# A change to a kernel

A Trainium2 kernel in raw Bass. Each change is traced through the code before it is run; then its result is given, and at the end why.

## The inputs

From the reference program:

~~~python
D_MODEL = 2048
BATCH = 1
SEQ = 256
DEPTH = 2
D_MIX = D_MODEL
EPS = 1e-6
SWA_HEAD_DIM = 64
SWA_HEADS = D_MIX // 2 // SWA_HEAD_DIM
SWA_KV_HEADS = 4
SWA_GROUP = SWA_HEADS // SWA_KV_HEADS
SWA_WIDTH = SWA_HEADS * SWA_HEAD_DIM
SWA_KV_WIDTH = SWA_KV_HEADS * SWA_HEAD_DIM
WINDOW = 128
ROT_DIM = SWA_HEAD_DIM // 4
ROPE_THETA = 500000.0
SG_WIDTH = D_MIX // 4
SG_GROUPS = 8
SG_GROUP_DIM = SG_WIDTH // SG_GROUPS
SG_CHUNK = 128
GLA_HEADS = 4
GLA_WIDTH = D_MIX // 4
GLA_DV = GLA_WIDTH // GLA_HEADS
GLA_DK = GLA_DV // 2
GLA_KEY_WIDTH = GLA_HEADS * GLA_DK
GLA_GATE_RANK = 16
GLA_GATE_TAU = 16.0
GLA_CHUNK = 64
IN_SIZES = (SWA_WIDTH, SWA_KV_WIDTH, SWA_KV_WIDTH,
            SG_WIDTH, SG_WIDTH,
            GLA_KEY_WIDTH, GLA_KEY_WIDTH, GLA_WIDTH,
            GLA_GATE_RANK,
            D_MIX)
IN_PROJ_WIDTH = SWA_WIDTH + 2 * SWA_KV_WIDTH + 2 * SG_WIDTH + 2 * GLA_KEY_WIDTH + GLA_WIDTH + GLA_GATE_RANK + D_MIX
CHUNK = 64
Q_BLOCK = 128
HA = 8
HB = 4
def setup_inputs(seed=0):
    out = dict(first_inputs(seed))
    for name, value in second_inputs(seed + 1).items():
        if name != "x":
            out[name + "_2"] = value
    return out
def setup_inputs(seed=0):
    import zlib
    import numpy as np
    out = dict(_drawn_inputs(seed))
    spreads = {}
    factors = {'swa_sinks': 7.861,
     'sg_ln_g': 6.328,
     'sg_ln_b': 8.0,
     'gla_b_gate': 3.141,
     'gla_norm_g': 2.973,
     'attn_norm_2': 3.655,
     'q_a_norm_2': 8.0,
     'kv_a_norm_2': 8.0,
     'lambda_q1_2': 7.929,
     'lambda_q2_2': 3.064,
     'lambda_k2_2': 3.648,
     'diff_subln_2': 5.616,
     'rel_bias_2': 7.268,
     'final_norm_2': 2.797}
    for name, (base, spread) in spreads.items():
        noise = np.random.default_rng([zlib.crc32(name.encode()), seed]).standard_normal(out[name].shape)
        drawn = base * np.exp(spread * noise) if base else spread * noise
        out[name] = __import__('jax').numpy.asarray(drawn.astype(out[name].dtype))
    for name, factor in factors.items():
        out[name] = (out[name] * factor).astype(out[name].dtype)
    return out
~~~

## The kernel

This version passes the check below. Parts that the changes do not touch are left out, as marked.

~~~python
from contextlib import ExitStack
import math
import numpy as np
import concourse.bass as bass
from concourse import mybir
F32 = mybir.dt.float32
F32R = mybir.dt.float32r
I32 = mybir.dt.int32
ACT = mybir.ActivationFunctionType
ALU = mybir.AluOpType
AX = mybir.AxisListType
P = 128
TOK = 2
D = 2048
KC = D // P
DEPTH = 2
# ... lines 17 to 20 left out
AHEAD = 2
TAIL = 4
GROUP = 1024
COLS = 512
LINE = 512
HD = 64
QH, KVH = 16, 4
C_Q, C_K, C_V, C_SU, C_SV, C_CQ, C_CK, C_CV, C_CG, C_Z = 0, 1024, 1280, 1536, 2048, 2560, 2816, 3072, 3584, 3600
# ... lines 29 to 33 left out
C_CQ2, C_CKV, C_KR, C_QB, C_KB, C_VB, C_QC, C_KC, C_VC = 0, 384, 512, 576, 1088, 1600, 2112, 2624, 3136
# ... lines 35 to 86 left out
class Tally:
    def __init__(self):
        self.n = {}
    def __call__(self, sem, by=1):
        self.n[sem.name] = self.n.get(sem.name, 0) + by
        return self.n[sem.name]
    def so_far(self, sem):
        return self.n.get(sem.name, 0)
# ... lines 95 to 124 left out
class Job:
    def __init__(self, name, w, chunks, ncols, width, lhs, col0=0, lhs0=0, evac="act", swept=False,
                 pinned=False, tail=0, paired=False):
        self.name, self.w, self.chunks, self.width, self.lhs = name, w, chunks, width, lhs
        self.kind = name.rstrip("01")
        self.layer = int(name[len(self.kind)])
        self.tiles = ncols // width
        self.col0, self.lhs0, self.evac, self.swept, self.pinned = col0, lhs0, evac, swept, pinned
        self.turns = self.tiles - pinned
        self.tail, self.paired = tail, paired
        per = per_group(width)
        self.groups = [(k, min(per, chunks - k)) for k in range(0, chunks, per)]
    def steps(self):
        tiles, groups = range(self.tiles), range(len(self.groups))
# ... lines 139 to 144 left out
def build(nc, io):
    ctx = ExitStack()
    with ctx:
        cursor = [(nc.sbuf_base + 63) // 64 * 64]
        made = {}
        def at(name, shape, dt, offset):
            made[name] = nc.alloc_sbuf_tensor_at(name, shape, dt, offset=offset)
            return made[name]
        def words(shape):
            return int(np.prod(shape[1:]))
        def sb(name, shape, dt=F32):
# ... lines 156 to 158 left out
        class Area:
            def __init__(self, start):
                self.start = self.end = start
# ... lines 162 to 173 left out
        stat = sb("stat", [P, 64])
# ... lines 175 to 177 left out
        smax = sb("smax", [P, 4, 4])
        ssum = sb("ssum", [P, 4, 4])
        sden = sb("sden", [P, 4, 4])
        srec = sb("srec", [P, 4, 4])
# ... lines 182 to 196 left out
        A1 = Area(work_at)
        proj = A1("proj", [P, TOK, W1])
        sinks = A1("sinks", [P, DEPTH, QH])
# ... lines 200 to 205 left out
        sgwT = at("sgwT", [P, SGG, P], F32, A1.end)
        glx = A1("glx", [P, 2, 2 * P])
        glb = A1("glb", [P, 2, 2 * P])
        keys2 = [v[:].rearrange("p k n -> p (k n)") for v in (glx, glb)]
        rotation_tmp = [v[:, i, 0:(QH + KVH) * HALF] for v in (glx, glb) for i in range(2)]
        A1g = Area(A1.end)
        probs = A1("probs", [P, 2, COLS + 8])
        probsT = A1("probsT", [P, 2, COLS])
        gle = A1g("gle", [P, 2, 2, 2 * P])
# ... lines 215 to 221 stand in the diff
        qlev = A1k("qlev", [P, 2, 2, 2, P])
        klev = A1k("klev", [P, 2, 2, 2 * P])
        pairs = A1k("pairs", [P, 3, COLS])
        cgT = pairs[0:RANK, 2, 0:2 * P]
        probs_more = A1("probs_more", [P, COLS + 8])
        xn = proj[:, :, C_Z:C_Z + D]
        gate_row = proj[:, :, D:D + GROUP]
        gp = [proj[:, i // 2, D + i % 2 * COLS:D + (i % 2 + 1) * COLS] for i in range(4)]
        gate_out = nc.dram_tensor("gate_out", (DEPTH, D), F32, kind="Internal").ap()
# ... lines 231 to 233 left out
        A2 = Area(work_at)
        proj2 = A2("proj2", [P, TOK, W2])
        qm = A2("qm", [P, TOK, HA * (NOPE + ROPE)])
        y_mla = qm[:, :, 0:HA * VA]
        kv_at = A2.end
        kv = A2("kv", [P, TOK, HA * (NOPE + VA)])
        probs2 = A2("probs2", [P, 2, COLS])
        q_rope = at("q_rope", [P, TOK, HA, ROPE], F32, A2.end - 4 * 2 * COLS)
        probs2T = A2("probs2T", [P, 2, COLS])
        k_rope = at("k_rope", [P, TOK, 2, ROPE], F32, A2.end - 4 * 2 * COLS)
# ... lines 244 to 250 stand in the diff
        lam4 = A2k("lam4", [P, 4, HD])
        lamt = A2k("lamt", [P, 2, HD])
        A2q = Area(A2.end)
        cT_hi = A2q("cT_hi", [P, 4, 2 * P], F32R)
        cT_lo = A2q("cT_lo", [P, 4, 2 * P], F32R)
        qaT = A2("qaT", [P, HA, 2 * P])
# ... lines 257 to 259 left out
        dtmp = A2v("dtmp", [P, 2, P])
# ... lines 261 to 269 left out
        for area, end in ((A1, nc.sbuf_usable_end), (A2, nc.sbuf_usable_end), (A2m, nc.sbuf_usable_end),
                          (A1k, A1.end), (A2v, kv_at + 4 * 2 * HA * (NOPE + VA))):
            assert area.end <= end, (area.start, area.end, end)
        ps = ctx.enter_context(nc.psum_tensor("ps", [P, 8, COLS], F32))
        def sem(name):
            return ctx.enter_context(nc.semaphore(name))
        raw_landed = [sem(f"raw_landed{i}") for i in range(RAW_SLOTS)]
        class S:
# ... lines 278 to 290 left out
            act_bank_filled = sem("act_bank_filled")
            act_bank_drained = sem("act_bank_drained")
            dve_bank_filled = sem("dve_bank_filled")
            dve_bank_drained = sem("dve_bank_drained")
            act_step = sem("act_step")
            dve_step = sem("dve_step")
# ... lines 297 to 303 left out
            neg_max_ready = sem("neg_max_ready")
            probs_ready = sem("probs_ready")
# ... lines 306 to 333 left out
            late_ready = sem("late_ready")
            v_ready = sem("v_ready")
            spatial_masked = sem("spatial_masked")
            gate_ready = sem("gate_ready")
# ... lines 338 to 346 stand in the diff
        loads = []
        group_at = []
        multiplied_of = {}
        mods_at = {}
# ... lines 351 to 358 left out
        def plan(*parts, mods=()):
# ... lines 360 to 370 left out
            for step, (_, _, times) in enumerate(steps):
# ... lines 372 to 375 left out
                while loaded <= min(step + AHEAD, len(steps) - 1):
                    job, q, _ = steps[loaded]
# ... lines 378 to 394 left out
        def product(name, lhs, **how):
            _, _, _, chunks, col0, ncols, width = shapes[name]
# ... lines 397 to 448 left out
        def ahead(jobs_):
            groups = list(each_group(jobs_))
            upto = 0
            for q, group in enumerate(groups):
                end = min(q + AHEAD + 1, len(groups))
# ... lines 454 to 463 left out
        class Walk:
            def __init__(self, *steps):
                self.steps, self.at = steps, 0
# ... lines 467 to 471 left out
            def spread(self, first, last, mixer, slots):
                self.upto(first)
                for share in shares(slots):
                    self.upto(first + int((last - first) * share))
                    next(mixer)
                finish(mixer)
# ... lines 478 to 482 left out
            return 2 * ((job.T + i) % 2) + t
        jobs_tailed = [job.name for job in order if job.tail]
        def tile_multiplied(job, i):
# ... lines 486 to 494 stand in the diff
                width = (t + 1) * P + (1 if self is swa else 0)
                return self.probs[g % len(self.probs)][:, 0:len(hs) * width].rearrange("p (h k) -> p h k", h=len(hs))
            def slots(self, l):
                return (len(self.prep) + 1) // 2 + len(self.groups) + self.lags[l]
        def repeat(ap, times):
            return ap.unsqueeze(1).broadcast_to([ap.shape[0], times, ap.shape[-1]])
        def spread(ap, times):
            return ap.unsqueeze(2).broadcast_to([ap.shape[0], ap.shape[-1], times])
        def flat(ap):
            return ap.rearrange("p h n -> p (h n)")
        def head_pairs(src, col, stride, width, heads, dst):
# ... lines 506 to 529 stand in the diff
        def mla_scores(t, hs):
            n = slice(t * P, (t + 1) * P)
            out = []
            for j in range(0, len(hs), 2):
                out.append((j, 2, qrT[:, hs[j] // 2, n], krT[:, :, 0:(t + 1) * P], True, False))
                out += [(j + a, 1, qaT[:, hs[j + a], n], kaT[:, hs[j + a], 0:(t + 1) * P].unsqueeze(1), False, a == 1)
                        for a in range(2)]
            return out
        mla.scores = mla_scores
        mla.v = lambda h, kk: kv[:, kk, h * 256 + NOPE:(h + 1) * 256]
        mla.prep = (head_pairs(qm, 0, 192, NOPE, HA, qaT)
                    + head_pairs(kv, 0, 256, NOPE, HA, kaT)
                    + [([(0, P, flat(qrT[:, h:h + 2]))], [q_rope[:, t, 2 * (h + a):2 * (h + a) + 2].rearrange("p h d -> p (h d)")
                                                          for a in range(2) for t in range(TOK)]) for h in range(0, HA // 2, 2)]
                    + [([(0, ROPE, krT[0:ROPE, 0]), (ROPE, P, krT[ROPE:P, 1])],
                        [k_rope[:, t].rearrange("p h d -> p (h d)") for t in range(TOK)])])
# ... lines 546 to 560 stand in the diff
        chk.k = lambda h: kaT[:, h]
        chk.scores = lambda t, hs: own(chk, t, hs)
        chk.v = lambda h, kk: proj2[:, kk, C_VC + h * P:C_VC + (h + 1) * P]
        chk.prep = head_pairs(proj2, C_QC, P, P, 4, qaT) + head_pairs(proj2, C_KC, P, P, 4, kaT)
        chk.masks = lambda t, hs: [(0, len(hs), bias_c[:, hs[0]:hs[0] + len(hs), (1 - t) * P:])]
        chk.out = lambda t, hs: proj2[:, t, C_QC + hs[0] * P:C_QC + (hs[-1] + 1) * P].rearrange("p (h d) -> p h d", d=P)
# ... lines 567 to 601 left out
        def x_complete(eng, l, half):
# ... lines 603 to 606 left out
            else:
                eng.wait_ge(S.x_ready, 4 * DEPTH)
        @block.sync
        def _(sp):
# ... lines 611 to 614 left out
            for G, (src, size) in enumerate(loads):
# ... lines 616 to 622 left out
                sp.dma_start(raw[:, slot, 0:size], src).then_inc(raw_landed[slot], 16)
# ... lines 624 to 628 left out
        def _(pool):
            n = Tally()
            def rsqrt(cnt, at=0):
                pool.wait_ge(S.var_ready, n(S.var_ready))
                pool.tensor_tensor(stat[:, 8 + at:8 + at + cnt], stat[:, at:at + cnt], minus_half[:, 0:cnt], ALU.pow
                                   ).then_inc(S.rstd_ready, 1)
# ... lines 635 to 644 stand in the diff
                             (sinks[:], io["swa_sinks"].partition_broadcast(P)),
                             (gnorm[:], io["gla_norm_g"].partition_broadcast(P)),
                             (gup[:], io["gla_w_gate_up"].rearrange("l r n -> r l n")),
                             (levels[:], io["levels"])):
                pool.dma_start(dst, src).then_inc(S.small_landed, 16)
            for l in range(DEPTH):
                if l:
# ... lines 652 to 661 stand in the diff
                    rsqrt(2)
                pool.wait_ge(S.neg_max_ready, len(swa.groups) * l + 1)
                pool.dma_start(sgwT[:], io["sg_wT"][l]).then_inc(S.rows_landed, 16)
                if l:
# ... lines 666 to 671 left out
            for l in range(DEPTH):
# ... lines 673 to 675 left out
                pool.memset(krT[0:ROPE, 1], 0.0).then_inc(S.rope_padded, 1)
                pool.wait_ge(S.rope_padded, 2 * l + 2)
                pool.dma_start(lam4[:], io["lambdas"][l].partition_broadcast(P)).then_inc(S.rows_landed, 16)
                pool.dma_start(bias_d[:], io["diff_bias"].rearrange("p (h k) -> p h k", h=4)).then_inc(S.rows_landed, 16)
# ... lines 680 to 689 stand in the diff
                rsqrt(2)
            pool.wait_ge(S.group_multiplied, jobs["down11"].L)
            pool.dma_start(frow[:], io["final_norm_2"].partition_broadcast(P)).then_inc(S.rows_landed, 16)
            rsqrt(1, 0)
            rsqrt(1, 1)
        @block.scalar
        def _(act):
            n = Tally()
            def link(ins):
                ins.then_inc(S.act_step, 1)
                act.wait_ge(S.act_step, n(S.act_step))
# ... lines 701 to 708 left out
            def evacuate(job, i):
# ... lines 710 to 729 left out
                for t in range(TOK):
                    src = ps[:, bank(job, i, t), 0:job.width]
                    c = job.col0 + i * job.width
                    f, scale = ACT.Copy, 1.0
                    if kind == "z":
                        dst, f = proj[:, t, c:c + job.width], ACT.Silu
                    elif kind == "uq":
                        if i == 0 and t == 0:
                            act.wait_ge(S.rstd_ready, rstd_value(l, 1))
                        dst, scale = qm[:, t, c:c + job.width], stat[:, 12 + t:13 + t]
                    elif kind == "ukv":
                        dst, scale = kv[:, t, c:c + job.width], stat[:, 14 + t:15 + t]
                    else:
                        if kind == "c2" and i == 0:
                            act.wait_ge(S.rstd_ready, rstd_value(l, 0))
                        dst, scale = proj2[:, t, c:c + job.width], stat[:, 8 + t:9 + t]
# ... lines 746 to 748 left out
            def split_bank(dst, b, scale=None, bias=None, layer=None):
                act.wait_ge(S.act_bank_filled, n(S.act_bank_filled))
# ... lines 751 to 756 left out
                if scale is None:
                    act.activation(hf[:, u % 2].rearrange("p c n -> p (c n)"), src, ACT.Copy).then_inc(S.act_bank_drained, 1)
                    act.wait_ge(S.act_bank_drained, n.so_far(S.act_bank_filled))
                else:
                    for c in range(2):
# ... lines 762 to 765 left out
                        a.then_inc(S.act_bank_drained if c else S.act_step, 1)
                    act.wait_ge(S.act_step, n(S.act_step))
                    act.wait_ge(S.act_bank_drained, n.so_far(S.act_bank_filled))
                act.activation(dst[:, 2 * b:2 * b + 2], hf[:, u % 2], ACT.Copy).then_inc(S.lhs_hi, 1)
            def copy_u(job, i):
# ... lines 771 to 774 left out
                act.activation(u[:, i % 2], ps[:, b:b + 2, 2 * P:4 * P], ACT.Copy).then_inc(S.u_copied, 1)
# ... lines 776 to 781 left out
            def square_sum(t, i, src, junk):
                act.activation(junk, src[:, t, i * COLS:(i + 1) * COLS], ACT.Square,
                               accum_out=stat[:, 16 + 4 * t + i:17 + 4 * t + i]).then_inc(S.squares_ready, 1)
# ... lines 785 to 807 left out
            def out_squares(job, i, tokens=range(TOK)):
                for t in tokens:
                    a = act.activation(probs[:, t, 0:COLS], ps[:, bank(job, i, t)], ACT.Square,
                                       accum_out=stat[:, 16 + 4 * t + i:17 + 4 * t + i])
# ... lines 812 to 856 left out
            def bank_copy(dst, width=COLS, scale=1.0):
                parts_copy([(0, dst.shape[0], dst)], width, scale)
            def parts_copy(parts, width=COLS, scale=1.0):
                act.wait_ge(S.act_bank_filled, n(S.act_bank_filled))
                b = 6 + (n.so_far(S.act_bank_filled) - 1) % 2
                for p0, p1, dst in parts:
                    src = ps[p0:p1, b, 0:width]
                    if len(dst.shape) == 3:
                        src = src.rearrange("p (h n) -> p h n", h=dst.shape[1])
                    a = act.activation(dst, src, ACT.Copy, scale=scale)
                a.then_inc(S.act_bank_drained, 1)
            def attention(m, l):
                for i, (parts, sources) in enumerate(m.prep):
# ... lines 870 to 890 stand in the diff
                parts_copy([(0, GDK, gq[0:GDK, 0]), (GDK, P, gq[GDK:P, 1])], scale=GDK ** -0.5)
                yield
                bank_copy(gk[:].rearrange("p k n -> p (k n)"))
                act.wait_ge(S.gla_logits, l + 1)
                link(act.activation(f(gle[:, 0]), f(gle[:, 0]), ACT.Exp, scale=-1.0))
                act.activation(f(gle[:, 0]), f(gle[:, 0]), ACT.Ln, bias=K["ones"][:, 0:1]).then_inc(S.gla_ln, 1)
                yield
                yield
                for lev in range(1, LEVELS + 2):
# ... lines 900 to 902 left out
                    act.activation(f(glf[:, lev % 2]), f(gle[:, lev % 2]), ACT.Exp, scale=-1.0 / 16).then_inc(S.gla_factor, 1)
# ... lines 904 to 927 left out
            def mla_steps(l):
                act.wait_ge(S.lam_in, l + 1)
                act.activation(stat[:, 48:50], stat[:, 48:50], ACT.Exp).then_inc(S.lam_exp, 1)
# ... lines 931 to 946 left out
            for l in range(DEPTH):
# ... lines 948 to 959 left out
                first, last, slots = mix1(l)
# ... lines 961 to 970 left out
            for l in range(DEPTH):
                c2, oc_, up = (jobs[name] for name in (f"c2{l}", f"oc{l}", f"up{l}0"))
                walk.upto(c2.L + 2)
                if l == 0:
                    for i in range(D // COLS):
                        walk.upto(c2.L + 7 + i)
                        act.wait_ge(S.x_ready, 4 * (DEPTH - 1) + i + 1)
# ... lines 978 to 981 left out
                act.wait_ge(S.act_step, n.so_far(S.act_step))
# ... lines 983 to 987 left out
                first, last, slots = mix_mla(l)
                walk.spread(first, last, mla_steps(l), slots)
                first, last, slots = mix_dif(l)
                walk.spread(first, last, dif_steps(l), slots)
                first, last, slots = mix_chk(l)
# ... lines 993 to 998 left out
            act.wait_ge(S.rstd_ready, rstd_value(DEPTH, 1))
            act.activation(fx[:, 1, 0:FINAL], fx[:, 1, 0:FINAL], ACT.Copy, scale=stat[:, 9:10]).then_inc(S.late_ready, 1)
# ... lines 1001 to 1003 left out
        def _(dve):
            n = Tally()
            def link(ins):
                ins.then_inc(S.dve_step, 1)
                dve.wait_ge(S.dve_step, n(S.dve_step))
            def lo(job, j, L):
# ... lines 1010 to 1012 left out
                dve.tensor_tensor(blocks(w_lo, r, c, w), blocks(raw, r, c, w), hi_blocks(s, c, w).bitcast(F32),
                                  ALU.subtract).then_inc(S.group_read, 1)
# ... lines 1015 to 1022 left out
            def tail(job, t):
# ... lines 1024 to 1060 left out
                dve.wait_ge(S.rows_landed, 16 * (ROWS1 * DEPTH + ROWS2 * DEPTH + 1))
# ... lines 1062 to 1067 left out
                dve.tensor_scalar(v, v, stat[:, 8 + t:9 + t], None, ALU.mult).then_inc(S.final_ready, 1)
# ... lines 1069 to 1076 left out
            def square_u(job, i):
                dve.wait_ge(S.u_copied, up_tiles(job, i))
                b, v = bank(job, i, 0), u[:, i % 2]
                dve.tensor_tensor(v, ps[:, b:b + 2, 0:2 * P], v, ALU.add).then_inc(S.dve_evacuated, 1)
                dve.wait_ge(S.dve_evacuated, job.E + i + 1)
                dve.scalar_tensor_tensor(out=v, in0=v, scalar=0.0, in1=v, op0=ALU.max, op1=ALU.mult).then_inc(S.u_ready, 1)
            def split_u(job, i):
                dve.wait_ge(S.u_rounded, up_tiles(job, i))
                k = slice(2 * i, 2 * i + 2)
                dve.tensor_tensor(uT_lo[:, k], u[:, i % 2], uT_hi[:, k].bitcast(F32), ALU.subtract).then_inc(S.u_split, 1)
            def evacuate(job, i):
# ... lines 1088 to 1097 left out
                if job.kind in ("inb", "inc", "ind"):
# ... lines 1099 to 1101 left out
                    dve.tensor_tensor(v, v, ps[:, b:b + TOK, 0:job.width], ALU.add).then_inc(S.dve_evacuated, 1)
# ... lines 1103 to 1112 left out
            def dve_bank():
                u = n(S.dve_bank_filled)
                dve.wait_ge(S.dve_bank_filled, u)
                return 4 + (u - 1) % 2
            def drained(ins):
                ins.then_inc(S.dve_bank_drained, 1)
                dve.wait_ge(S.dve_bank_drained, n(S.dve_bank_drained))
            def mod_product(l, block, part, G):
                dve.wait_ge(raw_landed[G % RAW_SLOTS], 16 * (G // RAW_SLOTS + 1))
                w = raw[:, G % RAW_SLOTS]
                dve.scalar_tensor_tensor(out=w, in0=w, scalar=1.0, in1=c_row[:, part],
                                         op0=ALU.mult, op1=ALU.mult,
                                         accum_out=mod_part[:, l, block, part:part + 1]).then_inc(S.group_read, 1)
# ... lines 1126 to 1128 left out
            def mod_pair(l, block, part, G):
# ... lines 1130 to 1132 left out
                dve.scalar_tensor_tensor(out=w, in0=w, scalar=1.0, in1=c_row[:].rearrange("p a n -> p (a n)"),
                                         op0=ALU.mult, op1=ALU.mult,
                                         accum_out=mod_part[:, l, block, 0:1]).then_inc(S.group_read, 2)
# ... lines 1136 to 1138 left out
            def quarter_columns(l, q):
# ... lines 1140 to 1145 left out
                dve.scalar_tensor_tensor(out=hcol[:, k], in0=m[:, 1], scalar=1.0, in1=cols1[:, l, k],
                                         op0=ALU.add, op1=ALU.mult).then_inc(S.hcol_ready, 1)
            def y_part(l, k):
# ... lines 1149 to 1151 left out
                dve.tensor_tensor(y, y, proj[:, :, c:c + w], ALU.mult).then_inc(S.y_ready, 1)
# ... lines 1153 to 1186 left out
            def final_columns(i, t):
                dve.wait_ge(S.rows_landed, 16 * (ROWS1 * DEPTH + ROWS2 * DEPTH + 1))
# ... lines 1189 to 1191 left out
            def split_bank(job, b):
# ... lines 1193 to 1195 left out
                dve.tensor_tensor(dst_lo[:, 2 * b:2 * b + 2], hf[:, u_ % 2],
                                  dst_hi[:, 2 * b:2 * b + 2].bitcast(F32), ALU.subtract).then_inc(S.lhs_ready, 1)
# ... lines 1198 to 1211 left out
            def rstd():
                dve.wait_ge(S.rstd_ready, n.so_far(S.var_ready))
            def rotate(heads_at, cos, sin, half, tmp, out_at=None):
# ... lines 1215 to 1221 left out
                dve.tensor_tensor(out_at(0, half), a, b, ALU.subtract)
                return dve.tensor_tensor(out_at(half, 2 * half), c, d, ALU.add)
            def attention(m, l, meanwhile=()):
                meanwhile = iter(meanwhile)
                for i in range((len(m.prep) + 1) // 2):
                    if i:
# ... lines 1228 to 1233 stand in the diff
                    if s_ >= m.lags[l]:
                        out(m, s_ - m.lags[l])
                    yield
            def softmax(m, l, g):
                t, hs = m.groups[g]
                nk, nh, r = (t + 1) * P, len(hs), g % 4
                b = dve_bank()
# ... lines 1241 to 1247 stand in the diff
                    if j1 < nh:
                        link(a)
                drained(a)
                a = dve.tensor_reduce(smax[:, r, 0:nh], e, AX.X, ALU.max, negate=True)
                a.then_inc(S.neg_max_ready, 1)
            def out(m, g):
                t, hs = m.groups[g]
                nh, r = len(hs), g % 4
                b = dve_bank()
# ... lines 1257 to 1273 stand in the diff
                else:
                    dve.wait_ge(S.dve_evacuated, jobs["ind0"].E + 3)
                heads = QH + KVH
                tmp = [v.rearrange("p (h n) -> p h n", h=heads) for v in rotation_tmp]
                for t in range(TOK):
                    qk = proj[:, t, 0:heads * HD].rearrange("p (h d) -> p h d", d=HD)
                    cos, sin = repeat(cs1[:, 0, t], heads), repeat(cs1[:, 1, t], heads)
# ... lines 1281 to 1312 left out
            def spatial_mask(l):
                dve.wait_ge(S.rows_landed, rows_value(1, l))
                dve.tensor_tensor(sgwT[:], sgwT[:], repeat(K["tril"], SGG), ALU.mult).then_inc(S.spatial_masked, 1)
            def spatial(l):
# ... lines 1317 to 1327 left out
                for half in range(2):
# ... lines 1329 to 1336 left out
                    drained(a)
                yield
            def dist(lev):
                e = gle[:, lev % 2]
                if lev <= LEVELS:
# ... lines 1342 to 1345 left out
                    dve.tensor_tensor(e1, mid, g1, ALU.subtract).then_inc(S.gla_dist, 1)
# ... lines 1347 to 1363 left out
            def consume(lev):
                if lev > LEVELS:
                    b = dve_bank()
                    drained(dve.tensor_copy(pairs[:, 2], ps[:, b]))
                elif lev:
# ... lines 1369 to 1372 left out
                    drained(dve.copy_predicated(late, mask.unsqueeze(1).broadcast_to([P, 2 * GH, P // 2 // half, half]),
                                                ps[:, b].rearrange("p (g b n) -> p g b n", g=2 * GH, n=half)))
                else:
                    for t in range(TOK):
                        b = dve_bank()
                        drained(dve.copy_predicated(pairs[:, t].rearrange("p (h n) -> p h n", h=GH),
                                                    repeat(levels[:, 0:P], GH),
                                                    ps[:, b].rearrange("p (h n) -> p h n", h=GH)))
            def gla(l):
# ... lines 1382 to 1384 left out
                drained(dve.tensor_scalar(glx[:, 1], ps[:, b, 2 * P:4 * P], cols1[:, l, 73:74], None, ALU.add))
# ... lines 1386 to 1411 left out
                for t in range(TOK):
                    b = dve_bank()
                    drained(dve.tensor_copy(oc[:, t * COLS:(t + 1) * COLS], ps[:, b]))
# ... lines 1415 to 1435 left out
            def mla_steps(l):
                dve.wait_ge(S.rows_landed, rows_value(2, l, "first"))
                link(dve.tensor_tensor(lamt[:], lam4[:, 0:2], lam4[:, 2:4], ALU.mult))
                dve.tensor_reduce(stat[:, 48:50], lamt[:], AX.X, ALU.add).then_inc(S.lam_in, 1)
# ... lines 1440 to 1536 left out
            for l in range(DEPTH):
# ... lines 1538 to 1544 left out
                first, last, slots = mix_mla(l)
# ... lines 1546 to 1550 left out
                first, last, slots = mix_dif(l)
                walk.spread(first, last, dif_steps(l, lam_init), slots)
                first, last, slots = mix_chk(l)
# ... lines 1554 to 1558 left out
                dve.tensor_tensor(stat[:, 56:58], stat[:, 8:10], stat[:, 8:10], ALU.mult).then_inc(S.rstd_squared, 1)
            walk.upto(state["L"])
        @block.tensor
        def _(pe):
            n = Tally()
            def act_bank():
                u = n(S.act_bank_filled) - 1
                if u >= 2:
                    pe.wait_ge(S.act_bank_drained, u - 1)
                return 6 + u % 2
            def dve_bank():
                u = n(S.dve_bank_filled) - 1
                if u >= 2:
                    pe.wait_ge(S.dve_bank_drained, u - 1)
                return 4 + u % 2
            def dve_done():
                pe.wait_ge(S.dve_bank_drained, n.so_far(S.dve_bank_filled))
            def transposes(sources, rows=P):
                b = act_bank()
                for j, s in enumerate(sources):
                    mm = pe.transpose(ps[0:rows, b, j * P:(j + 1) * P], s, ident)
                mm.then_inc(S.act_bank_filled, 1)
            def multiply(job, i, j, L, led_to):
# ... lines 1582 to 1598 left out
                mm = group_product(job, i, j, L, (0,), led_to)
                if j == len(job.groups) - 1:
                    mm.then_inc(S.first_token, 1)
                    for back in reversed(range(job.tail)):
                        group_product(job, i, j - back, L - back, (1,)).then_inc(S.group_multiplied, 1)
            def group_product(job, i, j, L, tokens, led_to=None):
# ... lines 1605 to 1624 left out
                for c, t, o in terms:
                    mm = pe.matmul(o, rows(lo, c, t), wh[:, c], start=False, stop=stop and c == cnt - 1)
                return mm
            def turned_product(job, i, j, L, led_to):
# ... lines 1629 to 1640 left out
                for c, f, o in terms:
                    mm = pe.matmul(o[:, 0:2 * P], wl[:, c, f * P:(f + 1) * P], hT_hi[:, k0 + c],
# ... lines 1643 to 1673 left out
            def turn(job, b):
# ... lines 1675 to 1679 left out
                elif kind == "c2" and l == 0:
                    pe.wait_ge(S.x_ready, 4 * (DEPTH - 1) + b // 2 + 1)
# ... lines 1682 to 1713 left out
            def spread(first, last, mixer, slots):
                walk.upto(first)
                for share in shares(slots):
                    more = first + int((last - first) * share) - walk.at
                    take(fill, more)
                    next(mixer)
                    take(product, more)
                    walk.at += more
                finish(mixer)
            def attention(m, l):
                for i, (_, sources) in enumerate(m.prep):
                    if m is mla and i == m.roped:
                        pe.wait_ge(S.rotated, n(S.rotated))
                    transposes(sources)
# ... lines 1728 to 1733 stand in the diff
                        nk = (t + 1) * P
                        if s == 0:
                            pe.wait_ge(S.act_bank_drained, prepared)
                            if m.padded:
                                pe.wait_ge(*m.padded(l))
                        b = dve_bank()
                        o = ps[:, b, 0:len(hs) * nk].rearrange("p (h k) -> p h k", k=nk)
                        for j, w, q, k, first, last in m.scores(t, hs):
                            mm = pe.matmul(o[:, j:j + w], q, k, start=first, stop=last)
                        mm.then_inc(S.dve_bank_filled, 1)
                    copied = n.so_far(S.act_bank_filled)
# ... lines 1745 to 1764 stand in the diff
                dve_done()
                pe.wait_ge(S.v_ready, TOK * (l + 1))
                pe.wait_ge(S.spatial_masked, l + 1)
                for half in range(2):
                    b = dve_bank()
                    for j in range(4):
                        g = 4 * half + j
                        mm = pe.matmul(ps[:, b, j * P:(j + 1) * P].rearrange("p (n c) -> p n c", n=TOK), sgwT[:, g],
                                       proj[:, :, C_SV + g * SGD:C_SV + (g + 1) * SGD], start=True, stop=True)
                    mm.then_inc(S.dve_bank_filled, 1)
                yield
            def gla(l):
# ... lines 1777 to 1782 left out
                prepared = n.so_far(S.act_bank_filled)
                yield
                pe.wait_ge(S.act_bank_drained, prepared)
                transposes([proj[:, t, C_CK + kt * P:C_CK + (kt + 1) * P] for kt in range(2) for t in range(TOK)])
                prepared = n.so_far(S.act_bank_filled)
                b = dve_bank()
                for kt in range(2):
                    mm = pe.matmul(ps[:, b, kt * 2 * P:(kt + 1) * 2 * P], gup[:, l, kt * P:(kt + 1) * P], cgT,
                                   start=True, stop=True)
                mm.then_inc(S.dve_bank_filled, 1)
                yield
                def level(lev):
                    if lev == 0:
                        for t in range(TOK):
                            b = dve_bank()
                            n_ = slice(t * P, (t + 1) * P)
                            for kt in range(2):
                                mm = pe.matmul(ps[:, b, kt * 2 * P:(kt + 1) * 2 * P].rearrange("p (v n) -> p v n", v=2),
                                               gk[:, kt, n_], gq[:, :, kt, n_], start=True, stop=True)
                            mm.then_inc(S.dve_bank_filled, 1)
# ... lines 1803 to 1807 left out
                    for t in range(tiles):
                        for kt in range(2):
                            at = (t * 2 + kt) * 2 * width
                            mm = pe.matmul(ps[:, b, at:at + 2 * width].rearrange("p (v n) -> p v n", v=2),
                                           k[:, kt, t * P:(t + 1) * P], q[:, :, kt, t * width:(t + 1) * width],
                                           start=True, stop=True)
                    mm.then_inc(S.dve_bank_filled, 1)
                pe.wait_ge(S.act_bank_drained, prepared)
# ... lines 1816 to 1823 left out
                for t in range(TOK):
                    b = dve_bank()
                    terms = [(0, 0)] if t == 0 else [(1, 1), (2, 0)]
                    for h in range(GH):
                        for a, (i, sv) in enumerate(terms):
                            mm = pe.matmul(ps[:, b, h * P:(h + 1) * P], pairs[:, i, h * P:(h + 1) * P],
                                           proj[:, sv, C_CV + h * P:C_CV + (h + 1) * P],
                                           start=a == 0, stop=a == len(terms) - 1)
                    mm.then_inc(S.dve_bank_filled, 1)
# ... lines 1833 to 1900 left out
~~~

## The check

Each version is built for the chip and then run in the instruction-level simulator with its race detector on. The run must end, and the outputs must be finite and agree with the reference within bounds. A version can fail by a data race, a semaphore race, a deadlock, NaN or inf, wrong values, a read of memory that it has not written, or a refusal by the build. The simulator fills memory that was never written with NaN and refuses most reads of bytes that still belong to an earlier tile.

## Change 1, to the kernel above

~~~diff
--- before.py
+++ after.py
@@ -215,7 +215,8 @@
         glf = A1g("glf", [P, 2, 2, 2 * P])
         A1k = Area(A1.end)
         q1T = A1("q1T", [P, QH // 2, 2 * P])
-        k1T = A1("k1T", [P, KVH, 2, 2 * P])
+        k1T = A1("k1T", [P, KVH, 2 * P])
+        probs_last = A1("probs_last", [P, KVH * 2 * P])[:, 0:COLS + 8]
         sgln = A1("sgln", [P, 2, COLS])
         gq = A1k("gq", [P, 2, 2, 2 * P])
         gk = A1k("gk", [P, 2, 2 * P])
@@ -244,7 +245,8 @@
         bias_d = A2("bias_d", [P, 4, 2 * P])
         qrT = A2("qrT", [P, HA // 2, 2 * P])
         krT = A2("krT", [P, 2, 2 * P])
-        kaT2 = at("kaT2", [P, 4, 2, 2 * P], F32, A2.end)
+        kaT2 = at("kaT2", [P, 4, 2 * P], F32, A2.end)
+        probs2_more = at("probs2_more", [P, 2, COLS], F32, A2.end + 4 * 4 * 2 * P)
         A2k = Area(A2.end)
         kaT = A2("kaT", [P, HA, 2 * P])
         rt = A2k("rt", [P, 2, COLS])
@@ -338,9 +340,7 @@
             gate_written = sem("gate_written")
             gate_landed = sem("gate_landed")
             ang_ready = sem("ang_ready")
-            swa_padded = sem("swa_padded")
             rope_padded = sem("rope_padded")
-            dif_padded = sem("dif_padded")
         jobs = {}
         order = []
         state = dict(G=0, L=0, T=0, act=0, dve=0)
@@ -486,9 +486,14 @@
             return job.L + job.steps().index((i, len(job.groups) - 1)) + 1
         block = ctx.enter_context(nc.Block())
         class Mixer:
-            def __init__(self, heads, dv, scale, probs, probsT, padded=None):
-                self.lags = [len(probs)] + [2] * (DEPTH - 1)
+            def __init__(self, heads, dv, scale, probs, probsT, padded=None, halved=False):
+                self.lags = [len(probs) if padded else 2] + [2] * (DEPTH - 1)
+                self.halved = halved
                 self.heads, self.dv, self.scale, self.probs, self.probsT, self.padded = heads, dv, scale, probs, probsT, padded
+                if halved:
+                    self.groups = [(t, list(range(h + a, h + 2 * size, 2))) for t, size in ((0, 4), (1, 2))
+                                   for h in range(0, heads, 2 * size) for a in range(2)]
+                    return
                 self.groups = [(t, list(range(h, h + size))) for t, size in ((0, 4), (1, 2)) for h in range(0, heads, size)]
             def e(self, g):
                 t, hs = self.groups[g]
@@ -506,24 +511,21 @@
             return [([(0, P, flat(dst[:, h:h + 2]))],
                      [src[:, t, col + (h + a) * stride:col + (h + a) * stride + width]
                       for a in range(2) for t in range(TOK)]) for h in range(0, heads, 2)]
-        def halves(dst, h):
-            return [(0, HD, dst[0:HD, h:h + 2, 0]), (HD, P, dst[HD:P, h:h + 2, 1])]
         def own(m, t, hs):
             return [(j, 1, m.q(h)[:, t * P:(t + 1) * P], m.k(h)[:, 0:(t + 1) * P].unsqueeze(1), True, True)
                     for j, h in enumerate(hs)]
-        def paired(m, t, hs):
-            return [(j, 2, m.q(hs[j])[:, t * P:(t + 1) * P], m.k(hs[j])[:, :, 0:(t + 1) * P], True, True)
-                    for j in range(0, len(hs), 2)]
-        swa = Mixer(QH, HD, HD ** -0.5, (probs[:, 0], probs[:, 1], probs_more), probsT, padded=lambda l: (S.swa_padded, 2 * (l + 1)))
+        def half_heads(m, t, hs):
+            return [(a, j, m.q(h)[a * HD:(a + 1) * HD, t * P:(t + 1) * P], m.k(h)[a * HD:(a + 1) * HD, 0:(t + 1) * P])
+                    for j, h in enumerate(hs) for a in range(2)]
+        swa = Mixer(QH, HD, HD ** -0.5, (probs[:, 0], probs[:, 1], probs_more, probs_last), probsT, halved=True)
         swa.q = lambda h: q1T[:, h // 2]
         swa.k = lambda h: k1T[:, h // (QH // KVH)]
-        swa.scores = lambda t, hs: paired(swa, t, hs)
         swa.v = lambda h, kk: proj[:, kk, C_V + (h // 4) * HD:C_V + (h // 4 + 1) * HD]
         swa.prep = head_pairs(proj, C_Q, P, P, QH // 2, q1T)
-        swa.prep += [(halves(k1T, h), [keys2[t][:, (h + a) * P:(h + a + 1) * P] for a in range(2) for t in range(TOK)])
+        swa.prep += [([(0, P, flat(k1T[:, h:h + 2]))], [keys2[t][:, (h + a) * P:(h + a + 1) * P] for a in range(2) for t in range(TOK)])
                      for h in range(0, KVH, 2)]
         swa.masks = lambda t, hs: [(0, len(hs), repeat(K["swa"][:, (1 - t) * P:], len(hs)))]
-        swa.out = lambda t, hs: proj[:, t, C_Q + hs[0] * HD:C_Q + (hs[-1] + 1) * HD].rearrange("p (h d) -> p h d", d=HD)
+        swa.out = lambda t, hs: proj[:, t, C_Q:C_Q + QH * HD].rearrange("p (h d) -> p h d", d=HD)[:, hs[0]:hs[-1] + 1:2]
         mla = Mixer(HA, VA, (NOPE + ROPE) ** -0.5, (probs2[:, 0], probs2[:, 1]), probs2T, padded=lambda l: (S.rope_padded, 2 * (l + 1)))
         mla.q = lambda h: qaT[:, h]
         mla.k = lambda h: kaT[:, h]
@@ -546,15 +548,14 @@
         mla.roped = HA
         mla.masks = lambda t, hs: [(0, len(hs), repeat(K["chunk"][:, (1 - t) * P:], len(hs)))]
         mla.out = lambda t, hs: y_mla[:, t, hs[0] * VA:(hs[-1] + 1) * VA].rearrange("p (h d) -> p h d", d=VA)
-        dif = Mixer(8, P, HD ** -0.5, (probs2[:, 0], probs2[:, 1]), probs2T, padded=lambda l: (S.dif_padded, 2 * (l + 1)))
+        dif = Mixer(8, P, HD ** -0.5, (probs2[:, 0], probs2[:, 1], probs2_more[:, 0], probs2_more[:, 1]), probs2T, halved=True)
         dif.q = lambda u: qaT[:, u // 2]
         dif.k = lambda u: kaT2[:, u // 2]
-        dif.scores = lambda t, hs: paired(dif, t, hs)
         dif.v = lambda u, kk: proj2[:, kk, C_VB + (u // 2) * P:C_VB + (u // 2 + 1) * P]
         dif.prep = head_pairs(proj2, C_QB, P, P, 4, qaT)
-        dif.prep += [(halves(kaT2, h), [proj2[:, t, C_KB + (h + a) * P:C_KB + (h + a + 1) * P]
+        dif.prep += [([(0, P, flat(kaT2[:, h:h + 2]))], [proj2[:, t, C_KB + (h + a) * P:C_KB + (h + a + 1) * P]
                                         for a in range(2) for t in range(TOK)]) for h in range(0, 4, 2)]
-        dif.masks = lambda t, hs: [(j, j + 2, repeat(bias_d[:, hs[j] // 2, (1 - t) * P:], 2)) for j in range(0, len(hs), 2)]
+        dif.masks = lambda t, hs: [(0, len(hs), bias_d[:, hs[0] // 2:hs[-1] // 2 + 1, (1 - t) * P:])]
         dif.out = lambda t, u: proj2[:, t, C_QB + (u // 2) * P:C_QB + (u // 2 + 1) * P]
         chk = Mixer(4, P, P ** -0.5, (probs2[:, 0], probs2[:, 1]), probs2T)
         chk.q = lambda h: qaT[:, h]
@@ -635,10 +636,6 @@
             pool.memset(minus_half[:], -0.5).then_inc(S.pool_step, 1)
             pool.wait_ge(S.pool_step, 1)
             pool.dma_start(stat[:, 32:34].bitcast(I32), io["positions"]).then_inc(S.positions_landed, 16)
-            pool.memset(k1T[HD:P, :, 0], 0.0).then_inc(S.swa_padded, 1)
-            pool.wait_ge(S.swa_padded, 1)
-            pool.memset(k1T[0:HD, :, 1], 0.0).then_inc(S.swa_padded, 1)
-            pool.wait_ge(S.swa_padded, 2)
             rsqrt(2)
             pool.wait_ge(S.group_multiplied, jobs["ind0"].L)
             for dst, src in ((cst[:, CONST_FIRST:], io["const"][:, CONST_FIRST:]), (cols2[:], io["cols2"]),
@@ -652,10 +649,6 @@
                     rsqrt(1, 1)
                     pool.wait_ge(S.rstd_ready, n.so_far(S.var_ready))
                     pool.wait_ge(S.x_ready, 4 * l)
-                    pool.memset(k1T[HD:P, :, 0], 0.0).then_inc(S.swa_padded, 1)
-                    pool.wait_ge(S.swa_padded, 2 * l + 1)
-                    pool.memset(k1T[0:HD, :, 1], 0.0).then_inc(S.swa_padded, 1)
-                    pool.wait_ge(S.swa_padded, 2 * l + 2)
                 pool.dma_start(sgln[:, 0], io["sg_ln_g"][l].partition_broadcast(P)).then_inc(S.norm_rows_landed, 16)
                 pool.dma_start(sgln[:, 1], io["sg_ln_b"][l].partition_broadcast(P)).then_inc(S.norm_rows_landed, 16)
                 if l == 0:
@@ -680,10 +673,6 @@
                 rsqrt(2)
                 rsqrt(4, 4)
                 pool.wait_ge(S.mla_done, l + 1)
-                pool.memset(kaT2[HD:P, :, 0], 0.0).then_inc(S.dif_padded, 1)
-                pool.wait_ge(S.dif_padded, 2 * l + 1)
-                pool.memset(kaT2[0:HD, :, 1], 0.0).then_inc(S.dif_padded, 1)
-                pool.wait_ge(S.dif_padded, 2 * l + 2)
                 pool.dma_start(bias_c[:], io["rel"][l]).then_inc(S.rows_landed, 16)
                 pool.dma_start(subln[:], io["diff_subln_2"][l].partition_broadcast(P)).then_inc(S.rows_landed, 16)
                 rsqrt(8)
@@ -870,21 +859,31 @@
                     parts_copy(parts, len(sources) * P)
                     if i % 2 or i == len(m.prep) - 1:
                         yield
+                if m.halved:
+                    for s in range(0, len(m.groups) + 2, 2):
+                        for g in (s - 2, s - 1) if s else ():
+                            bank_copy(m.probsT[:, g % 2])
+                        for g in (s, s + 1) if s < len(m.groups) else ():
+                            exponentials(m, g)
+                        yield
+                        yield
+                    return
                 for s in range(len(m.groups) + m.lags[l]):
                     g = s - m.lags[l] + 1
                     if 0 <= g < len(m.groups):
                         bank_copy(m.probsT[:, g % 2])
                     if s < len(m.groups):
-                        t, hs = m.groups[s]
-                        nk, r = (t + 1) * P, s % 4
-                        act.wait_ge(S.neg_max_ready, n(S.neg_max_ready))
-                        for j in range(len(hs)):
-                            e = m.e(s)[:, j]
-                            a = act.activation(e, e, ACT.Exp, bias=smax[:, r, j:j + 1], accum_out=ssum[:, r, j:j + 1])
-                            if j < len(hs) - 1:
-                                link(a)
-                        a.then_inc(S.probs_ready, 1)
+                        exponentials(m, s)
                     yield
+            def exponentials(m, g):
+                hs, r = m.groups[g][1], g % 4
+                act.wait_ge(S.neg_max_ready, n(S.neg_max_ready))
+                for j in range(len(hs)):
+                    e = m.e(g)[:, j]
+                    a = act.activation(e, e, ACT.Exp, bias=smax[:, r, j:j + 1], accum_out=ssum[:, r, j:j + 1])
+                    if j < len(hs) - 1:
+                        link(a)
+                a.then_inc(S.probs_ready, 1)
             f = lambda ap: ap.rearrange("p k n -> p (k n)")
             def gla(l):
                 bank_copy(cgT, 2 * P)
@@ -1228,6 +1227,18 @@
                         next(meanwhile, None)
                     yield
                 finish(meanwhile)
+                if m.halved:
+                    for s_ in range(0, len(m.groups) + 2, 2):
+                        for g in (s_, s_ + 1) if s_ < len(m.groups) else ():
+                            softmax(m, l, g)
+                        yield
+                        if s_ and m is dif:
+                            differences(s_ - 2)
+                        elif s_:
+                            out(m, s_ - 2)
+                            out(m, s_ - 1)
+                        yield
+                    return
                 for s_ in range(len(m.groups) + m.lags[l]):
                     if s_ < len(m.groups):
                         softmax(m, l, s_)
@@ -1241,7 +1252,7 @@
                 s = ps[:, b].rearrange("p (h k) -> p h k", h=nh)
                 e = m.e(g)
                 if m is swa:
-                    dve.tensor_copy(e[:, :, nk:nk + 1], sinks[:, l, hs[0]:hs[-1] + 1].unsqueeze(2))
+                    dve.tensor_copy(e[:, :, nk:nk + 1], sinks[:, l, hs[0]:hs[-1] + 1:2].unsqueeze(2))
                 for j0, j1, mask in m.masks(t, hs):
                     a = dve.scalar_tensor_tensor(out=e[:, j0:j1, 0:nk], in0=s[:, j0:j1], scalar=m.scale, in1=mask,
                                                  op0=ALU.mult, op1=ALU.add)
@@ -1257,17 +1268,22 @@
                 rec = srec[:, r, 0:nh]
                 link(dve.reciprocal(rec, ssum[:, r, 0:nh]))
                 o = ps[:, b, 0:nh * m.dv].rearrange("p (h d) -> p h d", h=nh)
-                if m is not dif:
-                    drained(dve.tensor_tensor(m.out(t, hs), o, spread(rec, m.dv), ALU.mult))
-                    return
-                link(dve.tensor_scalar(sden[:, r, 0:nh], rec, stat[:, 52:53], None, ALU.mult))
-                for j in range(0, nh, 2):
-                    link(dve.tensor_scalar(dtmp[:, 0], o[:, j + 1], sden[:, r, j + 1:j + 2], None, ALU.mult))
-                    a = dve.scalar_tensor_tensor(out=m.out(t, hs[j]), in0=o[:, j], scalar=rec[:, j:j + 1],
-                                                 in1=dtmp[:, 0], op0=ALU.mult, op1=ALU.subtract)
-                    if j + 2 < nh:
-                        link(a)
-                drained(a)
+                drained(dve.tensor_tensor(m.out(t, hs), o, spread(rec, m.dv), ALU.mult))
+            def differences(g):
+                t, hs = dif.groups[g]
+                nh, r = len(hs), g % 4
+                first, second = (ps[:, dve_bank(), 0:nh * P].rearrange("p (h d) -> p h d", h=nh) for _ in range(2))
+                link(dve.reciprocal(srec[:, r:r + 2, 0:nh], ssum[:, r:r + 2, 0:nh]))
+                link(dve.tensor_scalar(sden[:, r, 0:nh], srec[:, r + 1, 0:nh], stat[:, 52:53], None, ALU.mult))
+                for j, u in enumerate(hs):
+                    v = dif.out(t, u)
+                    a = dve.tensor_scalar(v, second[:, j], sden[:, r, j:j + 1], None, ALU.mult)
+                    link(a) if j < nh - 1 else drained(a)
+                for j, u in enumerate(hs):
+                    v = dif.out(t, u)
+                    a = dve.scalar_tensor_tensor(out=v, in0=first[:, j], scalar=srec[:, r, j:j + 1], in1=v,
+                                                 op0=ALU.mult, op1=ALU.subtract)
+                    link(a) if j < nh - 1 else drained(a)
             def rotation1(l):
                 if l:
                     dve.wait_ge(S.act_evacuated, jobs[f"in{l}"].E + 3)
@@ -1728,6 +1744,22 @@
                     prepared = n.so_far(S.act_bank_filled)
                     if i % 2 or i == len(m.prep) - 1:
                         yield
+                if m.halved:
+                    for s in range(0, len(m.groups) + 2, 2):
+                        if s == 0:
+                            pe.wait_ge(S.act_bank_drained, prepared)
+                        if s < len(m.groups):
+                            half_scores(m, s)
+                        for g in (s - 2, s - 1) if s else ():
+                            pe.wait_ge(S.probs_ready, n(S.probs_ready))
+                            turn_probs(m, g)
+                        copied = n.so_far(S.act_bank_filled)
+                        yield
+                        for g in (s - 2, s - 1) if s else ():
+                            pe.wait_ge(S.act_bank_drained, copied - 1 + g % 2)
+                            times_values(m, g)
+                        yield
+                    return
                 for s in range(len(m.groups) + m.lags[l]):
                     if s < len(m.groups):
                         t, hs = m.groups[s]
@@ -1745,20 +1777,32 @@
                     g = s - m.lags[l] + 1
                     if 0 <= g < len(m.groups):
                         pe.wait_ge(S.probs_ready, n(S.probs_ready))
-                        e, nk = m.e(g), (m.groups[g][0] + 1) * P
-                        transposes([e[:, h, k:k + P] for h in range(e.shape[1]) for k in range(0, nk, P)])
+                        turn_probs(m, g)
                     g = s - m.lags[l]
                     if g >= 0:
-                        t, hs = m.groups[g]
-                        b = dve_bank()
                         pe.wait_ge(S.act_bank_drained, copied)
-                        for j, h in enumerate(hs):
-                            for kk in range(t + 1):
-                                i = j * (t + 1) + kk
-                                mm = pe.matmul(ps[:, b, j * m.dv:(j + 1) * m.dv], m.probsT[:, g % 2, i * P:(i + 1) * P],
-                                               m.v(h, kk), start=kk == 0, stop=kk == t)
+                        times_values(m, g)
+                    yield
+            def half_scores(m, g):
+                t, hs = m.groups[g]
+                nk = (t + 1) * P
+                banks = [dve_bank(), dve_bank()]
+                for a, j, q, k in half_heads(m, t, hs):
+                    mm = pe.matmul(ps[:, banks[a], j * nk:(j + 1) * nk], q, k, start=True, stop=True)
+                    if j == len(hs) - 1:
                         mm.then_inc(S.dve_bank_filled, 1)
-                    yield
+            def turn_probs(m, g):
+                e, nk = m.e(g), (m.groups[g][0] + 1) * P
+                transposes([e[:, h, k:k + P] for h in range(e.shape[1]) for k in range(0, nk, P)])
+            def times_values(m, g):
+                t, hs = m.groups[g]
+                b = dve_bank()
+                for j, h in enumerate(hs):
+                    for kk in range(t + 1):
+                        i = j * (t + 1) + kk
+                        mm = pe.matmul(ps[:, b, j * m.dv:(j + 1) * m.dv], m.probsT[:, g % 2, i * P:(i + 1) * P],
+                                       m.v(h, kk), start=kk == 0, stop=kk == t)
+                mm.then_inc(S.dve_bank_filled, 1)
             def spatial(l):
                 for _ in range(spatial_slots(l) - 1):
                     yield
~~~

### Trace

1. Hunks in order.
- SBUF, part one: `k1T` shrinks to [P,4,256], and `probs_last` takes the freed words.
- SBUF, part two: `kaT2` shrinks to [P,4,256], and `probs2_more` follows it inside the `kaT` bytes.
- Semaphores `swa_padded` and `dif_padded` go.
- `Mixer` gains `halved`, with new groups and lags.
- Scores become `half_heads`; `prep`, `masks` and `out` of `swa` and `dif` are rewritten.
- Pool loses the padding memsets.
- ACT, DVE and PE get a halved loop, two yields per trip. DVE gets `differences`; PE gets `half_scores`, `turn_probs` and `times_values`.

2. Space, in floats. Old `k1T` held 4·2·256 = 2048; new `k1T` holds 1024 and `probs_last` 1024, so the total is unchanged. `probs2_more` starts 4·4·256 = 4096 B past `A2.end`, exactly after the new `kaT2`, and ends at float 2048, the end of `kaT` (8·256). Nothing grows.

3. Groups. For `swa`, t=0 gives [0,2,4,6], [1,3,5,7], [8,..14], [9,..15]. For t=1 the groups are [0,2], [1,3], and so on, eight in all, 12 total. For `dif` there are 2 + 4 = 6. Even g holds the even heads and g+1 the odd ones. Slots: `swa` declares 5 + 12 + 2 = 19; the halved loop runs s = 0..12, 7 trips of 2 yields, plus 5 prep yields = 19. `dif` runs 4 trips, 8 yields = 6 + 2. `mla` and `chk` keep lag 2.

4. Score operands. `half_scores(m, s)` takes even h, with q rows `a * HD:(a + 1) * HD` of `q1T[:, h // 2]`: head h in rows 0-63, h+1 in rows 64-127. The old `halves` took rows 64-127 of the same transpose for its second plane, so `keys2` already carries the key in both halves; the new flat copy writes all 128 rows of `k1T`. No zeros are needed, because each matmul contracts only 64 rows. For `dif` the pair u, u+1 sits in one 128-wide head in both operands. Values agree.

5. Row tiles and banks. The Trainium skill's PSUM page warns that two row tiles may not write one bank at once. `banks[a]` gives rows 0-63 one bank and rows 64-127 the other, so the warning is respected. Every matmul is `start=True, stop=True` on its own columns, so clearing bits harms no sum. Start partitions 0 and 64 are legal.

6. Fill order. PE: scores 0,1 are fills 1,2; s=2 gives scores 2,3 (fills 3,4), turns 0,1, then values 0,1 (fills 5,6); s=4 gives scores 4,5 (fills 7,8). DVE consumes softmax 0,1, softmax 2,3, out 0,1, softmax 4,5: the same order. The last trip has no scores, then values 10,11 and out 10,11. ACT copies 0,1, then runs exponentials 2,3; PE's turns 0,1 need only exponentials 0,1. No cycle appears.

7. Buffer reuse. Softmax 4 rewrites `probs[0]` after fill 7, and PE issued turn 0 before those scores; the skill states matmuls complete in program order. `probsT[:, 0]` is rewritten for g=2 after turn 2, which follows values 0. `copied - 1 + g % 2` gives the exact count for each of the two copies. `ssum[r]` for g=4 is written after softmax 4's `neg_max_ready`, which DVE issues after out 0.

8. Is `probs_last` overwritten by GLA? From the `q1T` start it covers floats 3072-3591. `klev` covers 2560-3583 and `pairs` starts at 3584, so both overlap it. PE reads it last in turn 11, and DVE's out 11 waits on the later fill. The memset of `pairs` is left out; anything DVE writes after the attention is ordered.

9. `probs2_more` shares bytes with `lam4` (floats 1024-1279). Layer 1's lambda DMA comes after pool's `rsqrt(8)` and a later `rsqrt(2)`, whose `var_ready` waits belong after the `dif` outputs; the old `kaT2` covered the same bytes. `chk` writes only floats 0-1023 of `kaT`, after PE's later transposes.

10. Shapes. `bias_d[:, 0:4, 128:]` matches nh=4, nk=128; `bias_d[:, 2:4, 0:]` matches [4,6] and [5,7]. `sinks[:, l, 0:7:2]` gives 4 columns. `swa.out` gives [P,4,64] at stride 128, matching `o`. The largest e is 4·129 = 516 of 520.

11. `differences` arithmetic: v = second·(1/ssum[r+1])·lambda, then first·(1/ssum[r]) − v, which equals the old formula. `r` is 0 or 2, so `r:r + 2` fits. Each instruction has one PSUM tensor. The write of `v` is waited for by `link` or `drained` before the second loop reads it.

12. Which bank does `drained` release? The first loop reads `second` and its `drained` brings the count to the fill of `first`, so a count that frees `first` arrives before `first` is read. With fills 5,6: `half_scores(4)` evaluates both `dve_bank()` waits (≥5 and ≥6) before any matmul, so both loops have ended. That closes the trips inside `dif`.

13. After `differences(4)` the next DVE-bank fill is `chk`'s first score, which takes one bank and waits only for the earlier count. That wait alone does not protect `first`. Other orderings exist: PE waits for `chk`'s copies from ACT after two prep slots, and PE's interleaved products use weights that DVE splits in `lo`, issued by the DVE walk after `differences(4)`. One such product in the first two `chk` slots orders the write, since DVE is strict FIFO and waited on its last drain. The step range of `mix_chk` and ACT's `dif_steps` are left out, so this stays open but probably covered.

14. Removed waits. Pool keeps `x_ready` before the `sgln` DMA and `mla_done` before `bias_c`. The PE waits on the two padding semaphores went with `padded`. No printed user is left.

15. Weighing. No certain fault was found. The riskiest access is `chk`'s first score write into the bank of `first`, possible as a data race only if no product falls before it; inside `dif`, `banks = [dve_bank(), dve_bank()]` closes the same question. The forecast is a pass, with a data race as the main alternative.

Verdict before the run: it passes the check (chance of passing: 69 in 100).

### Result

The version failed with a data race.

~~~text
PsumBankConflict: PSUM bank conflict (core 0): PE WRITE(ps) and the earlier DVE READ(ps) both use PSUM bank 4, partitions 0-31, and nothing orders them: the earlier instruction is DVE instruction #1095 and engine PE is only synchronized with DVE instructions through #1093.
Prior Instruction I-9551 : DVE TensorScalarPtr wait:S[dve_step]>=164 out=[dt.float32@proj2_94_set+4352:[[7296, 128], [1, 128]]] in=[dt.float32@ps_set+2176:[[4096, 128], [1, 128]], dt.float32@srec_62_set+9:[[16, 128], [1, 1]], dt.float32@proj2_94_set+4352:[[7296, 128], [1, 128]]] op0=AluOpType.mult reverse0=False op1=AluOpType.subtract reverse1=False apply_transpose=False is_tensor_scalar_addr=False is_scalar_tensor_tensor=True is_tensor_tensor_scan=False negate_second_output=False  update:S[dve_bank_drained]++1
Current Instruction I-18006 :  PE Matmult wait:S[dve_bank_drained]>=99 out=[dt.float32@ps_set+2048:[[4096, 128], [1, 128]]] in=[dt.float32@proj2_94_set+1856:[[7296, 128], [1, 128]], dt.float32@probs2T_99_set:[[1024, 128], [1, 128]]] start_tensor_calc=True stop_tensor_calc=False tile_size=(128, 128) tile_position=(0, 0) 
~~~

## Trying a fix

PE's matmul writes bank 4 (`ps_set+2048`) with `proj2` column 1856 = `C_VB + 256` as values and `probs2T` plane 0: it is `times_values(dif, 4)`. DVE #1095 reads bank 4, `ps_set+2176`, with `srec_62_set+9`, row 2 column 1: the last `first` read of `differences(2)`. Counting fills within `dif`, values 2 and 3 are fills 9 and 10, values 4 fill 11. The last trip, s=6, has no `half_scores`, so fill 11 waits only for drain 9, printed as 99. The added first-loop `drained(a)` gives drain 9 after reading `second`, fill 10 (#1093), while `first`, fill 9, is still to be read. The count must not reach a fill before its bank is read. Releasing both banks after the second loop supplies this, and also covers `chk`'s first score after `differences(4)`.

~~~diff
--- before.py
+++ after.py
@@ -1278,11 +1278,13 @@
                 for j, u in enumerate(hs):
                     v = dif.out(t, u)
-                    a = dve.tensor_scalar(v, second[:, j], sden[:, r, j:j + 1], None, ALU.mult)
-                    link(a) if j < nh - 1 else drained(a)
+                    link(dve.tensor_scalar(v, second[:, j], sden[:, r, j:j + 1], None, ALU.mult))
                 for j, u in enumerate(hs):
                     v = dif.out(t, u)
                     a = dve.scalar_tensor_tensor(out=v, in0=first[:, j], scalar=srec[:, r, j:j + 1], in1=v,
                                                  op0=ALU.mult, op1=ALU.subtract)
-                    link(a) if j < nh - 1 else drained(a)
+                    if j < nh - 1:
+                        link(a)
+                a.then_inc(S.dve_bank_drained, 2)
+                dve.wait_ge(S.dve_bank_drained, n(S.dve_bank_drained, 2))
             def rotation1(l):
                 if l:
~~~

Drains 9 and 10 now arrive together after the last `first` read, so fill 11 cannot start early; the same holds for the first fill of `chk`. Each call still adds two, and `Tally` records both, so later counts agree. No deadlock appears, since PE fills both value banks before needing either drain. `link` still orders the first loop's writes. The remaining risk is a second fault later in the run, likely only in left-out code around `chk` or layer 1. Chance of passing: 87 in 100.

The patched version passed the check.

The pass shows the race gone and no second fault behind it in this check; the patched version was not run on a chip. The patch cures the fault: both increments follow the last read of `first`. It releases `second`'s bank no later than its own count did before: count 10, which stands for that bank, already came only after the last read of `first`. Only the early count 9 moves, and the rest of the change is kept. `chk`'s first score is covered by the same count but no run tested it alone. `out` drains each bank in fill order and needs no mending.

## Why change 1 failed

The rule comes from `dve_bank()` on PE: it waits on a plain count, so for that wait alone to protect a bank, value k must mean that filled banks up to the k-th have been read. Before the change each `out` took one bank and drained it after its last read, so counts followed fills. A chip would be exposed too: the PSUM skill page says TensorE writing a bank and quadrant while VectorE reads it raises `PSUM_COLLISION` and can spoil data.

The trace in hindsight. Step 12 had the decisive fact, "a count that frees `first` arrives before `first` is read", then ended with "That closes the trips inside `dif`". It tested fills 5,6, where `half_scores` evaluates both waits, and never `differences(2)`, although step 6 had noted that the last trip has no scores. Running the count on to fill 11 would have shown the race.

Step 13 found the same hazard one call later; its "probably covered" stood on no printed order. That exposure was real as a count error, though no run reached it, and the patched version lacks it. Step 15 repeated the false closure.

Step 3 also miscounts: `swa.prep` has 4 + 2 = 6 entries, so 3 prep yields and 3 + 12 + 2 = 17 slots, not 19. The agreement it claimed still holds. Step 1 overstates the rewrite: the diff leaves `swa.masks` and `dif.out` unchanged.

To carry over. When one consumer holds two banks tracked by a single drained count, check that no increment runs ahead of the fill it stands for. An increment that does run ahead is safe only where another wait orders the next write after the reads. So run the final trip too, where the producer's extra waits may be absent.
